# A change to a kernel

A Trainium2 kernel in raw Bass. Each change is traced through the code before it is run; then its result is given, and at the end why.

## The inputs

From the reference program:

~~~python
D_MODEL = 1024
BATCH = 1
SEQ = 512
DEPTH = 1
ATTN_HEADS = 8
HEAD_DIM = 64
ATTN_WIDTH = ATTN_HEADS * HEAD_DIM
ROT_DIM = HEAD_DIM // 4
ROPE_THETA = 500000.0
DILATED_PATTERNS = ((128, 1), (512, 4), (2048, 16))
Q_BLOCK = 128
LRU_WIDTH = D_MODEL - ATTN_WIDTH
LRU_BLOCKS = 8
LRU_BLOCK = LRU_WIDTH // LRU_BLOCKS
CONV_WIDTH = 4
LRU_C = 8.0
IN_WIDTH = 3 * ATTN_WIDTH + 2 * LRU_WIDTH
D_FF = 4 * D_MODEL
EPS = 1e-6
kernel_name = "hymba_style_rglru_dilated_attn_block"
_drawn_inputs = setup_inputs
def setup_inputs(seed: int = 0) -> dict:
    key = jax.random.key(seed)
    ks = jax.random.split(key, 20)
    f32 = jnp.float32
    nrm = lambda k, shape, scale: jax.random.normal(k, shape, f32) * scale
    gain = lambda k, shape: 1.0 + 0.02 * jax.random.normal(k, shape, f32)
    x = jax.random.normal(ks[0], (BATCH, SEQ, D_MODEL), f32)
    u = jax.random.uniform(ks[9], (DEPTH, LRU_WIDTH), f32, 0.9, 0.999)
    a0 = u ** (1.0 / LRU_C)
    lru_lambda = jnp.log(a0) - jnp.log1p(-a0)
    return {
        "x": x,
        "norm1_g": gain(ks[1], (DEPTH, D_MODEL)),
        "w_in": nrm(ks[2], (DEPTH, D_MODEL, IN_WIDTH), D_MODEL ** -0.5),
        "conv_w": nrm(ks[3], (DEPTH, CONV_WIDTH, LRU_WIDTH), CONV_WIDTH ** -0.5),
        "conv_b": nrm(ks[4], (DEPTH, LRU_WIDTH), 0.02),
        "w_rgate": nrm(ks[5], (DEPTH, LRU_BLOCKS, LRU_BLOCK, LRU_BLOCK), LRU_BLOCK ** -0.5),
        "b_rgate": nrm(ks[6], (DEPTH, LRU_BLOCKS, LRU_BLOCK), 0.02),
        "w_igate": nrm(ks[7], (DEPTH, LRU_BLOCKS, LRU_BLOCK, LRU_BLOCK), LRU_BLOCK ** -0.5),
        "b_igate": nrm(ks[8], (DEPTH, LRU_BLOCKS, LRU_BLOCK), 0.02),
        "lru_lambda": lru_lambda,
        "attn_out_g": gain(ks[10], (DEPTH, ATTN_WIDTH)),
        "lru_out_g": gain(ks[11], (DEPTH, LRU_WIDTH)),
        "w_out": nrm(ks[12], (DEPTH, D_MODEL, D_MODEL), D_MODEL ** -0.5),
        "norm2_g": gain(ks[13], (DEPTH, D_MODEL)),
        "w_mlp_up": nrm(ks[14], (DEPTH, D_MODEL, D_FF), D_MODEL ** -0.5),
        "w_mlp_down": nrm(ks[15], (DEPTH, D_FF, D_MODEL), D_FF ** -0.5),
        "final_g": gain(ks[16], (D_MODEL,)),
    }
def setup_inputs(seed=0):
    import zlib
    import numpy as np
    out = dict(_drawn_inputs(seed))
    spreads = {}
    factors = {'b_rgate': 8.0,
     'b_igate': 8.0,
     'attn_out_g': 5.121,
     'lru_out_g': 5.056,
     'norm2_g': 3.597,
     'final_g': 2.856}
    for name, (base, spread) in spreads.items():
        noise = np.random.default_rng([zlib.crc32(name.encode()), seed]).standard_normal(out[name].shape)
        drawn = base * np.exp(spread * noise) if base else spread * noise
        out[name] = __import__('jax').numpy.asarray(drawn.astype(out[name].dtype))
    for name, factor in factors.items():
        out[name] = (out[name] * factor).astype(out[name].dtype)
    return out
~~~

## The kernel

This version passes the check below. Parts that the changes do not touch are left out, as marked.

~~~python
import concourse.bass as bass
from concourse import mybir
from contextlib import ExitStack
SEQ, D_MODEL, D_FF = 512, 1024, 4096
HEADS, HEAD_DIM, ROT = 8, 64, 16
WIDTH = HEADS * HEAD_DIM
CONV_WIDTH = 4
EPS = 1e-6
P = 128
COLS = 512
TILES = SEQ // P
KB = D_MODEL // P
CB = WIDTH // P
UNIT_KB = 2
PANEL_UNITS = KB // UNIT_KB
RAW = 4
RING = 6
MLP_RING = 8
GROUP_FF = 1024
GROUPS = D_FF // GROUP_FF
PARAM_ROWS = CONV_WIDTH * CB + 5 * CB
LAG = 2
MASKED = -1e30
IN_PANELS = [("q", 0), ("xl", 3), ("gl", 4), ("k", 1), ("v", 2)]
IN_UNITS = PANEL_UNITS * len(IN_PANELS)
IN_STEPS = TILES * len(IN_PANELS)
OUT_UNITS = 2 * PANEL_UNITS
MIX_UNITS = IN_UNITS + OUT_UNITS
GROUP_UNITS = 4 * PANEL_UNITS
GROUP_STEPS = 8
ITEMS = HEADS * TILES
TURN2_PAIR = (2, 1, 2, 3)
BANKS = 4
def layer_kernel(nc, x, norm1_g, w_in, conv_w, conv_b, w_rgate, b_rgate, w_igate, b_igate, lru_lambda,
# ... lines 35 to 37 left out
    ALU, ACT, AX = mybir.AluOpType, mybir.ActivationFunctionType, mybir.AxisListType
# ... lines 39 to 43 left out
    with ctx:
        def sb(name, shape, dt=f32, stack=ctx):
            return stack.enter_context(nc.sbuf_tensor(name, shape, dt))
        def sem(name):
            return ctx.enter_context(nc.semaphore(name))
        raw = sb("raw", [P, RAW, UNIT_KB, COLS])
        w_hi = [sb(f"w_hi{s}", [P, UNIT_KB, COLS], f32r) for s in range(RING)]
        w_lo = [sb(f"w_lo{s}", [P, UNIT_KB, COLS], f32r) for s in range(RING)]
        u_hi = sb("u_hi", [P, KB, SEQ], f32r)
        u_lo = sb("u_lo", [P, KB, SEQ], f32r)
# ... lines 54 to 68 left out
        sum_sq = sb("sum_sq", [P, 4, 2 * TILES])
        mean_sq = sb("mean_sq", [P, 5, TILES])
        rstd = sb("rstd", [P, 5, TILES])
        lru_sq = sb("lru_sq", [P, TILES])
        neg_max = sb("neg_max", [P, ITEMS])
        denom = sb("denom", [P, ITEMS])
        inv_denom = sb("inv_denom", [P, ITEMS])
        N1, ATT, N2, FIN, LRU = range(5)
        mixer = ExitStack()
        first = ExitStack()
        gate_in = sb("gate_in", [P, CB, SEQ], stack=first)
        decay_a = sb("decay_a", [P, CB, SEQ], stack=first)
        gelu_g = sb("gelu_g", [P, CB, SEQ], stack=first)
        conv_in = sb("conv_in", [P, CB, SEQ + CONV_WIDTH - 1], stack=first)
        first.close()
        lru_hi = sb("lru_hi", [P, CB, SEQ], f32r, stack=mixer)
        lru_lo = sb("lru_lo", [P, CB, SEQ], f32r, stack=mixer)
        att_hi = sb("att_hi", [P, CB, SEQ], f32r, stack=mixer)
        att_lo = sb("att_lo", [P, CB, SEQ + CONV_WIDTH - 1], f32r, stack=mixer)
        hidden = sb("hidden", [P, CB, SEQ], stack=mixer)
        gate_r = sb("gate_r", [P, CB, SEQ], stack=mixer)
        qT = sb("qT", [P, CB, SEQ], stack=mixer)
        kT = sb("kT", [P, CB, SEQ], stack=mixer)
        att = sb("att", [P, 2, WIDTH], stack=mixer)
        mixer.close()
        mlp = ExitStack()
        f_hi = sb("f_hi", [P, KB, SEQ], f32r, stack=mlp)
        f_lo = sb("f_lo", [P, KB, SEQ], f32r, stack=mlp)
        sb("tail_of_att_lo", [P, CB * (CONV_WIDTH - 1) + 4], stack=mlp)
        w_hi += [sb(f"w_hi{s}", [P, UNIT_KB, COLS], f32r, stack=mlp) for s in range(RING, MLP_RING)]
        w_lo += [sb(f"w_lo{s}", [P, UNIT_KB, COLS], f32r, stack=mlp) for s in range(RING, MLP_RING)]
        normed = sb("normed", [P, 2, D_MODEL], stack=mlp)
        final_gain = sb("final_gain", [P, D_MODEL], stack=mlp)
        relu = sb("relu", [P, 2, SEQ], stack=mlp)
        f_full = sb("f_full", [P, 2, SEQ], stack=mlp)
        ctx.enter_context(mlp)
        values = gate_r
        normed1 = hidden[:, :, :].rearrange("p (b a) s -> p b (a s)", b=2)
        gate_w = prob_t[:, :, :].rearrange("p g (c d) -> p g c d", d=P)
        ps = [ctx.enter_context(nc.psum_tensor(f"ps{2 * n}{2 * n + 1}", [P, 2 * COLS], f32)) for n in range(4)]
        def bank(b, cols=COLS):
            return ps[b // 2][:, (b % 2) * COLS:(b % 2) * COLS + cols]
        x_in = [sem(f"x_in{t}") for t in range(TILES)]
        raw_in = [sem(f"raw_in{s}") for s in range(RAW)]
        gain1_in, gain2_in, final_gain_in = sem("gain1_in"), sem("gain2_in"), sem("final_gain_in")
        tables_in, param_in, gate_w_in = sem("tables_in"), sem("param_in"), sem("gate_w_in")
        out_stored = [sem(f"out_stored{b}") for b in range(2)]
        pool_step, consts_ready, gate_w_clear = sem("pool_step"), sem("consts_ready"), sem("gate_w_clear")
        hi_done, lo_done, unit_used = sem("hi_done"), sem("lo_done"), sem("unit_used")
        step_done, in_evac, out_evac = sem("step_done"), sem("in_evac"), sem("out_evac")
        sq_done, rstd_ready = sem("sq_done"), sem("rstd_ready")
        row_normed, rows_turned = sem("row_normed"), sem("rows_turned")
        u_hi_done, u_ready = sem("u_hi_done"), sem("u_ready")
        dve_step, params_turned, params_ready, decay_ready = sem("dve_step"), sem("params_turned"), sem("params_ready"), sem("decay_ready")
        exp_lam = sem("exp_lam")
        roped, qk_turned, qk_evac = sem("roped"), sem("qk_turned"), sem("qk_evac")
        conv_done, gates_done, sig_done = sem("conv_done"), sem("gates_done"), sem("sig_done")
        a_done, tanh_done, a_sq_done, ix_done = sem("a_done"), sem("tanh_done"), sem("a_sq_done"), sem("ix_done")
        root_arg, root_done, y_done = sem("root_arg"), sem("root_done"), sem("y_done")
        y_sq_done, y_sq_added, lru_hi_done, lru_ready = sem("y_sq_done"), sem("y_sq_added"), sem("lru_hi_done"), sem("lru_ready")
        lru_sum_done, lru_sum_read, lru_rstd = sem("lru_sum_done"), sem("lru_sum_read"), sem("lru_rstd")
        scores_done, max_done, exp_done = sem("scores_done"), sem("max_done"), sem("exp_done")
        prob_turned, even_evac, odd_evac, pv_done = sem("prob_turned"), sem("even_evac"), sem("odd_evac"), sem("pv_done")
        att_out, att_sq, att_gained, att_turned = sem("att_out"), sem("att_sq"), sem("att_gained"), sem("att_turned")
        att_hi_done, att_ready, att_rstd = sem("att_hi_done"), sem("att_ready"), sem("att_rstd")
        sq2_done, rstd2_ready, row2_normed, rows2_turned = sem("sq2_done"), sem("rstd2_ready"), sem("row2_normed"), sem("rows2_turned")
        u2_hi_done, u2_ready = sem("u2_hi_done"), sem("u2_ready")
        up_done, up_free, down_done, down_free = sem("up_done"), sem("up_free"), sem("down_done"), sem("down_free")
        relu_done, squared, f_hi_done, f_ready = sem("relu_done"), sem("squared"), sem("f_hi_done"), sem("f_ready")
        mlp_unit_used = sem("mlp_unit_used")
        sq3_done, rstd3_ready, final_normed = sem("sq3_done"), sem("rstd3_ready"), sem("final_normed")
        def slot_of(n):
            if n < MIX_UNITS:
                return n % RING
            m = (n - MIX_UNITS) % MLP_RING
            return RING + m if m < 2 else (MIX_UNITS + m - MLP_RING) % RING
        def wait_unit_released(eng, n):
            if n < IN_UNITS:
                panel, q = divmod(n, PANEL_UNITS)
                if q == PANEL_UNITS - 1:
                    eng.wait_ge(step_done, TILES * (panel + 1))
                else:
                    eng.wait_ge(unit_used, (PANEL_UNITS - 1) * panel + q + 1)
                return
            used = (PANEL_UNITS - 1) * len(IN_PANELS)
            half, q = divmod(n - IN_UNITS, 2)
            if q == 0:
                eng.wait_ge(unit_used, used + half + 1)
            else:
                eng.wait_ge(step_done, IN_STEPS + (4, 8, 15, 16)[half])
        def wait_split_slot(eng, n):
            if n < MIX_UNITS:
                if n >= RING:
                    wait_unit_released(eng, n - RING)
            elif n < MIX_UNITS + 2:
                eng.wait_ge(pv_done, ITEMS)
            elif n < MIX_UNITS + MLP_RING:
                wait_unit_released(eng, n - MLP_RING)
        def wait_mlp_slot(eng, i, j, q):
            i, j = (i, j - 2) if j >= 2 else (i - 1, j + 2)
            if q < PANEL_UNITS - 1:
                eng.wait_ge(mlp_unit_used, 12 * i + 3 * j + q + 1)
            elif j < 2:
                eng.wait_ge(up_done, 8 * i + 4 * j + 4)
            else:
                eng.wait_ge(down_done, 8 * i + 4 * (j - 2) + 4)
        block = ctx.enter_context(nc.Block())
        @block.sync
        def _(sp):
            def load_x(t):
                sp.dma_start(xs[:, t, :], x[0, t * P:(t + 1) * P, :]).then_inc(x_in[t], 16)
            def load_unit(n, src):
                if n >= RAW:
                    sp.wait_ge(lo_done, n - RAW + 1)
                sp.dma_start(raw[:, n % RAW, :, :], src).then_inc(raw_in[n % RAW], 16)
            def in_unit(n):
                panel, q = divmod(n, PANEL_UNITS)
                c = IN_PANELS[panel][1] * COLS
                load_unit(n, w_in_v[:, UNIT_KB * q:UNIT_KB * (q + 1), c:c + COLS])
            load_x(0)
            in_unit(0)
            in_unit(1)
            load_x(1)
            in_unit(2)
            in_unit(3)
            load_x(2)
            load_x(3)
            row = 0
            for src in (conv_w[0].rearrange("j (c p) -> (j c) p", p=P), conv_b.rearrange("a (c p) -> (a c) p", p=P),
                        lru_lambda.rearrange("a (c p) -> (a c) p", p=P),
                        b_rgate[0].rearrange("(c e) d -> c e d", e=2), b_igate[0].rearrange("(c e) d -> c e d", e=2),
                        lru_out_g.rearrange("a (c p) -> (a c) p", p=P)):
                n = CONV_WIDTH * CB if row == 0 else CB
                dst = param_rows[row:row + n, :]
                if len(src.shape) == 3:
                    dst = dst.rearrange("c (e d) -> c e d", e=2)
                sp.dma_start(dst, src).then_inc(param_in, 16)
                row += n
            for n in range(4, IN_UNITS):
                in_unit(n)
                if n == PANEL_UNITS + 2:
                    sp.wait_ge(row_normed, TILES)
                    sp.dma_start(gain[:, :], norm2_g[0:1, :].to_broadcast([P, D_MODEL])).then_inc(gain2_in, 16)
            for half in range(4):
                rows, hf = divmod(half, 2)
                for q in range(2):
                    kb = CB * (1 - rows) + UNIT_KB * q
                    load_unit(IN_UNITS + 2 * half + q, w_out_v[:, kb:kb + UNIT_KB, hf * COLS:(hf + 1) * COLS])
            def group_unit(i, j, q):
                n = GROUP_UNITS * i + MIX_UNITS + PANEL_UNITS * j + q
                sp.wait_ge(lo_done, n - RAW + 1)
                if j < 2:
                    src = w_up_v[:, UNIT_KB * q:UNIT_KB * (q + 1), bass.ds(i * GROUP_FF + j * COLS, COLS)]
                else:
                    src = w_down_v[:, bass.ds(i * KB + UNIT_KB * q, UNIT_KB), (j - 2) * COLS:(j - 1) * COLS]
                sp.dma_start(raw[:, (MIX_UNITS + PANEL_UNITS * j + q) % RAW, :, :], src)\
                  .then_inc(raw_in[(MIX_UNITS + PANEL_UNITS * j + q) % RAW], 16)
            with sp.Fori(0, GROUPS) as i:
                for j in range(4):
                    for q in range(PANEL_UNITS):
                        group_unit(i, j, q)
            sp.dma_start(final_gain[:, :], final_g.rearrange("(a n) -> a n", a=1).to_broadcast([P, D_MODEL]))\
              .then_inc(final_gain_in, 16)
            for t in range(TILES):
                sp.wait_ge(final_normed, t + 1)
                sp.dma_start(out[0, t * P:(t + 1) * P, :], normed[:, t % 2, :]).then_inc(out_stored[t % 2], 16)
            for b in range(2):
                sp.wait_ge(out_stored[b], 16 * TILES // 2)
        @block.gpsimd
        def _(pool):
            steps = [0]
            def then(ins):
                steps[0] += 1
                ins.then_inc(pool_step, 1)
                pool.wait_ge(pool_step, steps[0])
# ... lines 244 to 250 left out
            def inverse_rms(kind, t, n, total, done):
                width = D_MODEL if kind in (N1, N2, FIN) else WIDTH
                then(pool.tensor_scalar(mean_sq[:, kind, t:t + n], total, 1.0 / width, EPS, ALU.mult, ALU.add))
                pool.tensor_tensor(rstd[:, kind, t:t + n], mean_sq[:, kind, t:t + n], minus_half[:, 0:n], ALU.pow)\
                    .then_inc(done, 1)
            def add_halves(kind, t):
                then(pool.tensor_tensor(sum_sq[:, kind, t:t + 1], sum_sq[:, kind, t:t + 1],
                                        sum_sq[:, kind, TILES + t:TILES + t + 1], ALU.add))
            def rope_tile(r):
# ... lines 260 to 263 left out
                sin = rope[:, t:t + 1, ROT:ROT + half].to_broadcast([P, HEADS, half])
                pool.wait_ge(in_evac, r + 1 if r < TILES else 2 * TILES + r + 1)
                if r == 0:
                    pool.wait_ge(tables_in, 48)
# ... lines 268 to 287 left out
            def attention_tile(t):
                pool.wait_ge(att_sq, t + 1)
                then(pool.tensor_tensor(att[:, 1, :], att[:, 0, :], attn_gain[:, :], ALU.mult))
                pool.tensor_copy(att[:, 1, 0:1], att[:, 1, 0:1]).then_inc(att_gained, 1)
                inverse_rms(ATT, t, 1, sum_sq[:, ATT, t:t + 1], att_rstd)
            def norm2_tile(t):
                pool.wait_ge(sq2_done, 2 * (t + 1))
                add_halves(N2, t)
                inverse_rms(N2, t, 1, sum_sq[:, N2, t:t + 1], rstd2_ready)
# ... lines 297 to 309 left out
        def _(pe):
            def three_passes(dst, a_hi, a_lo, b_hi, b_lo, first, last):
                pe.matmul(dst, a_hi, b_hi, start=first, stop=False)
                pe.matmul(dst, a_hi, b_lo, start=False, stop=False)
                return pe.matmul(dst, a_lo, b_hi, start=False, stop=last)
            def token_major(dst, act_hi, act_lo, kb, t, n, k, first, last):
                s = slot_of(n)
                return three_passes(dst, act_hi[:, kb, t * P:(t + 1) * P], act_lo[:, kb, t * P:(t + 1) * P],
                                    w_hi[s][:, k, :], w_lo[s][:, k, :], first, last)
            def channel_major(dst, kb, m, n, k, first, last):
                s = slot_of(n)
                return three_passes(dst, w_hi[s][:, k, m * P:(m + 1) * P], w_lo[s][:, k, m * P:(m + 1) * P],
                                    u_hi[:, kb, :], u_lo[:, kb, :], first, last)
            def turn_rows2(t):
                pe.wait_ge(row2_normed, t + 1)
                if t == 2:
                    pe.wait_ge(u2_ready, 1)
                turn_rows(normed, TURN2_PAIR[t], t, rows2_turned)
            def turn_rows(src, pair, t, done):
                for kb in range(KB):
                    last = pe.transpose(ps[pair][:, kb * P:(kb + 1) * P], src[:, t % 2, kb * P:(kb + 1) * P], ident[:, :])
                last.then_inc(done, 1)
            def turn_qk(r):
                pe.wait_ge(roped, r + 1)
                if r >= 2:
                    pe.wait_ge(qk_evac, r - 1)
                for c in range(CB):
                    last = pe.transpose(bank(6 + r % 2)[:, c * P:(c + 1) * P], prob[:, r % 3, c * P:(c + 1) * P], ident[:, :])
                last.then_inc(qk_turned, 1)
            def gates(c):
                pe.wait_ge(conv_done, c + 1)
                if c == 0:
                    pe.wait_ge(gate_w_in, 64)
                else:
                    pe.wait_ge(sig_done, 2 * c)
                pe.matmul(bank(2), gate_w[:, 0, c, :], hidden[:, c, :], start=True, stop=True)
                pe.matmul(bank(3), gate_w[:, 1, c, :], hidden[:, c, :], start=True, stop=True).then_inc(gates_done, 1)
            def lru_sums():
                pe.wait_ge(y_sq_added, CB - 1)
                for t in range(TILES):
                    last = pe.matmul(bank(7)[:, t:t + 1], conv_in[:, 0, t * P:(t + 1) * P], ones[:, :], start=True, stop=True)
                last.then_inc(lru_sum_done, 1)
            def scores(i):
                t, h = divmod(i, HEADS)
                e, n = h % 2 * HEAD_DIM, (t + 1) * P
                if h == 0:
                    pe.wait_ge(qk_evac, TILES + t + 1)
                if i >= 2:
                    pe.wait_ge(max_done, i - 1)
                pe.matmul(bank(2 + i % 2, n), qT[e:e + HEAD_DIM, h // 2, t * P:(t + 1) * P],
                          kT[e:e + HEAD_DIM, h // 2, 0:n], start=True, stop=True).then_inc(scores_done, 1)
            def turn_probs(i):
                pe.wait_ge(exp_done, i + 1)
                for kt in range(i // HEADS + 1):
                    last = pe.transpose(bank(4 + i % 2)[:, kt * P:(kt + 1) * P], prob[:, i % 3, kt * P:(kt + 1) * P], ident[:, :])
                last.then_inc(prob_turned, 1)
            def weighted_values(i):
                t, h = divmod(i, HEADS)
                pe.wait_ge(odd_evac if i % 2 else even_evac, i // 2 + 1)
                if i == 0:
                    pe.wait_ge(qk_evac, 2 * TILES)
# ... lines 371 to 382 left out
            def turn_att(t):
                pe.wait_ge(att_gained, t + 1)
                for c in range(CB):
                    last = pe.transpose(bank(6 + t % 2)[:, c * P:(c + 1) * P], att[:, 1, c * P:(c + 1) * P], ident[:, :])
                last.then_inc(att_turned, 1)
            def attention_hook(k):
                if 1 <= k <= ITEMS:
                    scores(k - 1)
                if 3 <= k <= ITEMS + 2:
                    turn_probs(k - 3)
                if 4 <= k <= ITEMS + 3:
                    weighted_values(k - 4)
                if k >= 14 and (k - 14) % HEADS == 0 and (k - 14) // HEADS < TILES:
                    turn_att((k - 14) // HEADS)
            def turn_rows1(t):
                pe.wait_ge(row_normed, t + 1)
                if t >= 2:
                    pe.wait_ge(u_ready, t - 1)
                turn_rows(normed1, 1 + t % 2, t, rows_turned)
            pe.wait_ge(consts_ready, 1)
            turn_rows1(0)
            for panel, (what, _) in enumerate(IN_PANELS):
                for m in range(TILES):
# ... lines 406 to 410 left out
                    for kb in range(KB):
# ... lines 412 to 415 left out
                        if what in ("xl", "gl"):
                            last = channel_major(bank(s % 2), kb, m, n, k, kb == 0, kb == KB - 1)
                        else:
                            last = token_major(bank(s % 2), u_hi, u_lo, kb, m, n, k, kb == 0, kb == KB - 1)
                        if kb == KB - 1:
                            last.then_inc(step_done, 1)
                        elif m == TILES - 1 and k == UNIT_KB - 1:
                            last.then_inc(unit_used, 1)
                        if k == 0:
# ... lines 425 to 447 left out
            for hf in range(2):
                for t in range(TILES):
                    r = TILES * hf + t
                    if r < 2:
                        pe.wait_ge(in_evac, IN_STEPS - 1 + r)
                    else:
                        pe.wait_ge(out_evac, r - 1)
                    if r == 0:
                        pe.wait_ge(lru_ready, CB)
                    for kb in range(CB):
# ... lines 458 to 462 left out
                        if kb == CB - 1:
                            last.then_inc(step_done, 1)
                        elif t == TILES - 1 and k == UNIT_KB - 1:
                            last.then_inc(unit_used, 1)
                        if k:
                            attention_hook(16 + 2 * r + q - LAG)
            for t in range(TILES):
                pe.wait_ge(att_ready, t + 1)
                for hf in range(2):
                    r = 8 + 2 * t + hf
                    pe.wait_ge(out_evac, r - 1)
                    for kb in range(CB):
# ... lines 475 to 479 left out
                        if kb == CB - 1:
                            last.then_inc(step_done, 1)
                        elif t == TILES - 1 and k == UNIT_KB - 1:
                            last.then_inc(unit_used, 1)
                        if k:
# ... lines 485 to 487 left out
            def mlp_panel(i, j):
                for m in range(TILES):
                    step = TILES * (j % 2) + m
                    pe.wait_ge(up_free if j < 2 else down_free, 8 * i + step + 1)
                    dst = bank((0 if j < 2 else BANKS) + step % BANKS)
                    for kb in range(KB):
                        q, k = divmod(kb, UNIT_KB)
                        n = MIX_UNITS + PANEL_UNITS * j + q
                        if m == 0 and k == 0:
                            pe.wait_ge(lo_done, GROUP_UNITS * i + n + 1)
                        if j < 2:
                            last = channel_major(dst, kb, m, n, k, kb == 0, kb == KB - 1)
                        else:
                            if j == 2 and m == 0:
                                pe.wait_ge(f_ready, 8 * i + kb + 1)
                            last = token_major(dst, f_hi, f_lo, kb, m, n, k, kb == 0, kb == KB - 1)
                        if kb == KB - 1:
                            last.then_inc(up_done if j < 2 else down_done, 1)
                        elif m == TILES - 1 and k == UNIT_KB - 1:
                            last.then_inc(mlp_unit_used, 1)
            half = SEQ // 2
            for hf in range(2):
                pe.wait_ge(u2_ready, 2 * (hf + 1))
                for m in range(TILES):
                    if hf == 0 and m < 2:
                        pe.wait_ge(out_evac, 15 + m)
                    for kb in range(KB):
                        q, k = divmod(kb, UNIT_KB)
                        n = MIX_UNITS + q
                        if hf == 0 and m == 0 and k == 0:
                            pe.wait_ge(lo_done, n + 1)
# ... lines 519 to 523 left out
                        if hf == 1 and kb == KB - 1:
                            last.then_inc(up_done, 1)
                        elif hf == 1 and m == TILES - 1 and k == UNIT_KB - 1:
                            last.then_inc(mlp_unit_used, 1)
                        if hf == 0 and m in (0, 2) and kb == 3:
# ... lines 529 to 538 left out
        def _(act):
            act.dma_start(gain[:, :], norm1_g[0:1, :].to_broadcast([P, D_MODEL])).then_inc(gain1_in, 16)
            def split_hi(n):
                act.wait_ge(raw_in[n % RAW], 16 * (n // RAW + 1))
                wait_split_slot(act, n)
                act.activation(w_hi[slot_of(n)][:, :, :], raw[:, n % RAW, :, :], ACT.Copy).then_inc(hi_done, 1)
            def row_sum1(t):
                act.wait_ge(x_in[t], 16)
                if t:
                    act.wait_ge(sq_done, t)
                act.activation(gate_r[:, 0:2, :].rearrange("p a s -> p (a s)"), xs[:, t, :], ACT.Square,
                               accum_out=sum_sq[:, N1, t:t + 1]).then_inc(sq_done, 1)
            def u_hi_tile(t, turned, done):
                act.wait_ge(turned, t + 1)
                pair = 1 + t % 2 if done is u_hi_done else TURN2_PAIR[t]
                act.activation(u_hi[:, :, t * P:(t + 1) * P], ps[pair][:, :].rearrange("p (k s) -> p k s", s=P),
                               ACT.Copy).then_inc(done, 1)
            def evacuate(s):
# ... lines 557 to 559 left out
                if what in ("q", "k"):
                    r = m if what == "q" else TILES + m
                    if r >= 3:
                        act.wait_ge(qk_turned, r - 2)
                    dst = prob[:, r % 3, :]
                elif what == "xl":
                    if m == 0:
                        act.wait_ge(consts_ready, 1)
                    dst = conv_in[:, m, CONV_WIDTH - 1:]
                elif what == "gl":
                    dst = gelu_g[:, m, :]
                else:
                    if m == 0:
                        act.wait_ge(root_arg, CB)
                    dst = values[:, m, :]
                act.activation(dst, bank(s % 2), ACT.Gelu_apprx_tanh if what == "gl" else ACT.Copy).then_inc(in_evac, 1)
            def sigmoids(c):
                act.wait_ge(gates_done, c + 1)
                if c == 0:
                    act.wait_ge(params_ready, 1)
                act.activation(gate_r[:, c, :], bank(2), ACT.Sigmoid, bias=params[:, 24 + c:25 + c]).then_inc(sig_done, 1)
                act.activation(gate_in[:, c, :], bank(3), ACT.Sigmoid, bias=params[:, 28 + c:29 + c]).then_inc(sig_done, 1)
            def decays(c):
                act.wait_ge(sig_done, 2 * c + 2)
                act.activation(decay_a[:, c, :], gate_r[:, c, :], ACT.Exp, scale=decay[:, 0, c:c + 1]).then_inc(a_done, 1)
                act.activation(gate_r[:, c, :], gate_r[:, c, :], ACT.Tanh, scale=decay[:, 1, c:c + 1]).then_inc(tanh_done, 1)
            def roots(c):
                act.wait_ge(root_arg, c + 1)
                act.activation(conv_in[:, c, 0:SEQ], conv_in[:, c, 0:SEQ], ACT.Sqrt).then_inc(root_done, 1)
            def lru_output(c):
                act.wait_ge(y_done, c + 1)
                act.activation(conv_in[:, c, 0:SEQ], hidden[:, c, :], ACT.Square).then_inc(y_sq_done, 1)
            def lru_output_hi(c):
                act.wait_ge(y_done, CB)
                act.activation(lru_hi[:, c, :], hidden[:, c, :], ACT.Copy, scale=params[:, 32 + c:33 + c]).then_inc(lru_hi_done, 1)
            def exponentials(i):
                n = (i // HEADS + 1) * P
                act.wait_ge(max_done, i + 1)
                act.activation(prob[:, i % 3, 0:n], prob[:, i % 3, 0:n], ACT.Exp, bias=neg_max[:, i:i + 1], scale=-1.0,
                               accum_out=denom[:, i:i + 1]).then_inc(exp_done, 1)
            def attention_hook(k):
                if 1 <= k <= ITEMS:
                    exponentials(k - 1)
                i = k - 3
                if 0 <= i < ITEMS and i % 2 == 0:
                    n = (i // HEADS + 1) * P
                    act.wait_ge(prob_turned, i + 1)
                    if i >= 2:
                        act.wait_ge(pv_done, i - 1)
                    act.activation(prob_t[:, 0, 0:n], bank(4, n), ACT.Copy).then_inc(even_evac, 1)
                if k >= 12 and (k - 12) % HEADS == 0 and (k - 12) // HEADS < TILES:
                    t = (k - 12) // HEADS
                    act.wait_ge(att_out, t + 1)
                    if t:
                        act.wait_ge(att_turned, t)
                    act.activation(att[:, 1, :], att[:, 0, :], ACT.Square, accum_out=sum_sq[:, ATT, t:t + 1]).then_inc(att_sq, 1)
                if k >= 15 and (k - 15) % HEADS == 0 and (k - 15) // HEADS < TILES:
                    t = (k - 15) // HEADS
                    act.wait_ge(att_turned, t + 1)
                    act.activation(att_hi[:, :, t * P:(t + 1) * P], bank(6 + t % 2).rearrange("p (c s) -> p c s", s=P),
                                   ACT.Copy).then_inc(att_hi_done, 1)
            def row_sum2(t, hf):
                act.wait_ge(out_evac, 8 + 2 * t + hf + 1)
                if t:
                    act.wait_ge(sq2_done, 2 * t + hf - 1)
                act.activation(prob_t[:, hf, :], xs[:, t, hf * COLS:(hf + 1) * COLS], ACT.Square,
                               accum_out=sum_sq[:, N2, TILES * hf + t:TILES * hf + t + 1]).then_inc(sq2_done, 1)
            row_sum1(0)
            split_hi(0)
            u_hi_tile(0, rows_turned, u_hi_done)
            split_hi(1)
            row_sum1(1)
            split_hi(2)
            split_hi(3)
            u_hi_tile(1, rows_turned, u_hi_done)
            row_sum1(2)
            row_sum1(3)
            for s in range(IN_STEPS):
                panel, m = divmod(s, TILES)
                n = PANEL_UNITS * (panel + 1)
                if m == 0 and s not in (12, 16):
                    split_hi(n)
                if m == 1 and s != 17:
                    split_hi(n + 1)
                if m == 3 and s != 19:
                    split_hi(n + 2)
                    if s != 15:
                        split_hi(n + 3)
                if s == 8:
                    sigmoids(3)
                if panel == 4:
                    for q in range(4):
                        if m == 1:
                            lru_output_hi(q)
                        if m == 0 and q == 2 or m == 2 and q == 0:
                            split_hi(n + m // 2)
                        attention_hook(4 * m + q - LAG)
                if s in (1, 2):
                    u_hi_tile(s + 1, rows_turned, u_hi_done)
                evacuate(s)
                if s == 2:
                    act.wait_ge(params_ready, 1)
                    act.activation(small[:, 0, :], params[:, 20:24], ACT.Abs).then_inc(exp_lam, 1)
                    act.wait_ge(exp_lam, 1)
                    act.activation(small[:, 1, :], small[:, 0, :], ACT.Exp, scale=-1.0).then_inc(exp_lam, 1)
                if 5 <= s <= 7:
                    sigmoids(s - 5)
                if s == 11:
                    act.wait_ge(decay_ready, 1)
                    for c in range(CB):
                        decays(c)
                if s == 12:
                    split_hi(n)
                if s == 13:
                    for c in range(CB):
                        roots(c)
                if s == 15:
                    split_hi(n + 3)
                if s in (14, 15):
                    lru_output(2 * s - 28)
                    lru_output(2 * s - 27)
            for r in range(8):
                attention_hook(16 + 2 * r - LAG)
                if r in (0, 1, 2, 3, 5, 6):
                    split_hi(IN_UNITS + 2 + min(r, 4) + (r == 6))
                attention_hook(17 + 2 * r - LAG)
            for r in range(8):
                attention_hook(32 + 2 * r - LAG)
                attention_hook(33 + 2 * r - LAG)
                if r == 1:
                    act.wait_ge(pv_done, ITEMS)
                if r % 2 and r < 7:
                    row_sum2(r // 2, 0)
                    row_sum2(r // 2, 1)
                if r in (5, 6):
                    u_hi_tile(r - 5, rows2_turned, u2_hi_done)
                if 3 <= r < 7:
                    split_hi(MIX_UNITS + r - 3)
            row_sum2(3, 0)
            u_hi_tile(2, rows2_turned, u2_hi_done)
            row_sum2(3, 1)
            split_hi(MIX_UNITS + PANEL_UNITS)
            u_hi_tile(3, rows2_turned, u2_hi_done)
            split_hi(MIX_UNITS + PANEL_UNITS + 1)
            act.sem_inc(up_free, BANKS)
            def split_hi_mlp(i, j, q):
                n = MIX_UNITS + PANEL_UNITS * j + q
                act.wait_ge(raw_in[n % RAW], (16 * GROUP_UNITS // RAW) * i + 16 * (n // RAW + 1))
                wait_mlp_slot(act, i, j, q)
                act.activation(w_hi[slot_of(n)][:, :, :], raw[:, n % RAW, :, :], ACT.Copy).then_inc(hi_done, 1)
            def activate(i, u):
                act.wait_ge(up_done, 8 * i + u + 1)
                if not (isinstance(i, int) and 8 * i + u - 1 <= 0):
                    act.wait_ge(squared, 8 * i + u - 1)
                act.activation(relu[:, u % 2, :], bank(u % BANKS), ACT.Relu).then_inc(up_free, 1)
                act.wait_ge(up_free, 8 * i + u + 1 + BANKS)
                act.activation(f_hi[:, u, :], relu[:, u % 2, :], ACT.Square).then_inc(f_hi_done, 1)
            def to_up1(i, first):
                for m in range(TILES):
                    if first:
                        if m >= 2:
                            split_hi(MIX_UNITS + PANEL_UNITS + m)
                    else:
                        split_hi_mlp(i, 1, m)
                    activate(i, m)
            def to_down(i):
                for m in range(TILES):
                    split_hi_mlp(i, 2, m)
                    activate(i, TILES + m)
                for m in range(TILES):
                    split_hi_mlp(i, 3, m)
            to_up1(0, True)
            with act.Fori(0, GROUPS - 1) as i:
                to_down(i)
                for m in range(TILES):
                    split_hi_mlp(i + 1, 0, m)
                to_up1(i + 1, False)
            to_down(GROUPS - 1)
            for hf in range(2):
                for t in range(TILES):
                    act.wait_ge(down_free, BANKS + 8 * (GROUPS - 1) + TILES * hf + t + 1)
                    if TILES * hf + t >= 2:
                        act.wait_ge(sq3_done, TILES * hf + t - 1)
                    else:
                        act.wait_ge(sq2_done, 2 * TILES)
                    act.activation(prob_t[:, t % 2, :], xs[:, t, hf * COLS:(hf + 1) * COLS], ACT.Square,
                                   accum_out=sum_sq[:, FIN, TILES * hf + t:TILES * hf + t + 1]).then_inc(sq3_done, 1)
        @block.vector
        def _(dve):
            steps = [0]
            def then(ins):
                steps[0] += 1
                ins.then_inc(dve_step, 1)
                dve.wait_ge(dve_step, steps[0])
            def split_lo(n):
                dve.wait_ge(hi_done, n + 1)
                s = slot_of(n)
                dve.tensor_tensor(w_lo[s][:, :, :], raw[:, n % RAW, :, :], w_hi[s][:, :, :].bitcast(f32), ALU.subtract)\
                   .then_inc(lo_done, 1)
            def norm_rows(kind, t, dst, ready, done, free=None):
                dve.wait_ge(ready, t + 1)
                if free is not None and t >= 2:
                    dve.wait_ge(free, t - 1)
                dve.scalar_tensor_tensor(dst[:, t % 2, :], xs[:, t, :], rstd[:, kind, t:t + 1], gain[:, :],
                                         ALU.mult, ALU.mult).then_inc(done, 1)
            def u_lo_tile(t, hi, done):
                dve.wait_ge(hi, t + 1)
                pair = 1 + t % 2 if done is u_ready else TURN2_PAIR[t]
                dve.tensor_tensor(u_lo[:, :, t * P:(t + 1) * P], ps[pair][:, :].rearrange("p (k s) -> p k s", s=P),
                                  u_hi[:, :, t * P:(t + 1) * P].bitcast(f32), ALU.subtract).then_inc(done, 1)
            def softplus():
                lam, e, z, z2, poly, rl = params[:, 20:24], small[:, 1, :], small[:, 2, :], small[:, 3, :], small[:, 4, :], small[:, 5, :]
                then(dve.tensor_scalar(z, e, 2.0, None, ALU.add))
# ... lines 773 to 784 left out
            def evacuate_qk(r):
                dve.wait_ge(qk_turned, r + 1)
                t = r % TILES
                dst = qT if r < TILES else kT
                dve.tensor_copy(dst[:, :, t * P:(t + 1) * P], bank(6 + r % 2).rearrange("p (c s) -> p c s", s=P)).then_inc(qk_evac, 1)
            def conv(c):
# ... lines 791 to 799 left out
            def root_argument(c):
                dve.wait_ge(a_done, c + 1)
                dve.tensor_tensor(conv_in[:, c, 0:SEQ], decay_a[:, c, :], decay_a[:, c, :], ALU.mult).then_inc(a_sq_done, 1)
                dve.wait_ge(a_sq_done, c + 1)
                dve.wait_ge(tanh_done, c + 1)
                dve.scalar_tensor_tensor(conv_in[:, c, 0:SEQ], conv_in[:, c, 0:SEQ], 1.0, gate_r[:, c, :], ALU.add, ALU.mult)\
                   .then_inc(root_arg, 1)
            def gated_input(c):
                dve.wait_ge(sig_done, 2 * c + 2)
                dve.tensor_tensor(gate_in[:, c, :], gate_in[:, c, :], hidden[:, c, :], ALU.mult).then_inc(ix_done, 1)
            def recurrence(c):
                dve.wait_ge(root_done, c + 1)
                dve.wait_ge(ix_done, c + 1)
                then(dve.tensor_tensor(gate_in[:, c, :], gate_in[:, c, :], conv_in[:, c, 0:SEQ], ALU.mult))
                then(dve.tensor_tensor_scan(hidden[:, c, :], decay_a[:, c, :], gate_in[:, c, :], 0.0, ALU.mult, ALU.add))
                dve.tensor_tensor(hidden[:, c, :], hidden[:, c, :], gelu_g[:, c, :], ALU.mult).then_inc(y_done, 1)
            def add_squares(c):
                dve.wait_ge(y_sq_done, c + 1)
                if c > 1:
                    dve.wait_ge(y_sq_added, c - 1)
                dve.tensor_tensor(conv_in[:, 0, 0:SEQ], conv_in[:, 0, 0:SEQ], conv_in[:, c, 0:SEQ], ALU.add)\
                   .then_inc(y_sq_added, 1)
            def lru_output_lo(c):
                dve.wait_ge(lru_hi_done, c + 1)
                dve.scalar_tensor_tensor(lru_lo[:, c, :], hidden[:, c, :], params[:, 32 + c:33 + c],
                                         lru_hi[:, c, :].bitcast(f32), ALU.mult, ALU.subtract).then_inc(lru_ready, 1)
            def attention_hook(k):
                if k >= 12 and (k - 12) % HEADS == 0 and (k - 12) // HEADS < TILES:
                    t = (k - 12) // HEADS
                    dve.wait_ge(pv_done, HEADS * (t + 1))
                    if t:
                        dve.wait_ge(att_gained, t)
                    then(dve.reciprocal(inv_denom[:, HEADS * t:HEADS * (t + 1)], denom[:, HEADS * t:HEADS * (t + 1)]))
                    dve.tensor_tensor(att[:, 0, :].rearrange("p (h d) -> p h d", d=HEAD_DIM),
                                      bank(6 + t % 2).rearrange("p (h d) -> p h d", d=HEAD_DIM),
                                      inv_denom[:, HEADS * t:HEADS * (t + 1)].unsqueeze(2).to_broadcast([P, HEADS, HEAD_DIM]),
                                      ALU.mult).then_inc(att_out, 1)
                if 1 <= k <= ITEMS:
                    i = k - 1
                    t = i // HEADS
                    n = (t + 1) * P
                    dve.wait_ge(scores_done, i + 1)
                    if i == 0:
                        dve.wait_ge(tables_in, 48)
                    if i >= 3:
                        dve.wait_ge(prob_turned, i - 2)
                    dve.tensor_tensor_reduce(out=prob[:, i % 3, 0:n], in0=bank(2 + i % 2, n), in1=bias8[:, SEQ - n:SEQ],
                                             scale=-1.0 / HEAD_DIM ** 0.5, scalar=3e38, op0=ALU.add, op1=ALU.min,
                                             accum_out=neg_max[:, i:i + 1]).then_inc(max_done, 1)
                i = k - 3
                if 0 <= i < ITEMS and i % 2:
                    n = (i // HEADS + 1) * P
                    dve.wait_ge(prob_turned, i + 1)
                    if i >= 2:
                        dve.wait_ge(pv_done, i - 1)
                    dve.tensor_copy(prob_t[:, 1, 0:n], bank(5, n)).then_inc(odd_evac, 1)
                if k >= 15 and (k - 15) % HEADS == 0 and (k - 15) // HEADS < TILES:
                    t = (k - 15) // HEADS
                    dve.wait_ge(att_hi_done, t + 1)
                    dve.tensor_tensor(att_lo[:, :, t * P:(t + 1) * P], bank(6 + t % 2).rearrange("p (c s) -> p c s", s=P),
                                      att_hi[:, :, t * P:(t + 1) * P].bitcast(f32), ALU.subtract).then_inc(att_ready, 1)
            def add_output(r):
                if r < 8:
                    hf, t = divmod(r, TILES)
                    scale = rstd[:, LRU, t:t + 1]
                    if r == 0:
                        dve.wait_ge(lru_rstd, 1)
                else:
                    t, hf = divmod(r - 8, 2)
                    scale = rstd[:, ATT, t:t + 1]
# ... lines 870 to 874 left out
            norm_rows(N1, 0, normed1, rstd_ready, row_normed)
            split_lo(0)
            u_lo_tile(0, u_hi_done, u_ready)
            split_lo(1)
            norm_rows(N1, 1, normed1, rstd_ready, row_normed)
            split_lo(2)
            split_lo(3)
            u_lo_tile(1, u_hi_done, u_ready)
            norm_rows(N1, 2, normed1, rstd_ready, row_normed, rows_turned)
            norm_rows(N1, 3, normed1, rstd_ready, row_normed, rows_turned)
            for s in range(IN_STEPS):
                panel, m = divmod(s, TILES)
                n = PANEL_UNITS * (panel + 1)
                if s == 7:
                    evacuate_qk(3)
                if s in (7, 8):
                    conv(s - 5)
                if s in (1, 2):
                    u_lo_tile(s + 1, u_hi_done, u_ready)
                if m == 0 and s != 16:
                    split_lo(n)
                if m == 1 and s != 17:
                    split_lo(n + 1)
                if m == 3 and s != 19:
                    split_lo(n + 2)
                    split_lo(n + 3)
                if s == 1:
                    dve.wait_ge(params_turned, 1)
                    dve.tensor_copy(params[:, :], bank(7)[:, 0:PARAM_ROWS]).then_inc(params_ready, 1)
                if s == 3:
                    dve.wait_ge(exp_lam, 2)
                    softplus()
                if 4 <= s <= 6:
                    evacuate_qk(m)
                if s in (5, 6):
                    conv(s - 5)
                if panel == 2:
                    gated_input(m)
                if panel == 3 and m >= 1:
                    evacuate_qk(TILES + m - 1)
                if s == 12:
                    for c in range(CB):
                        root_argument(c)
                if s in (14, 15):
                    recurrence(2 * s - 28)
                    recurrence(2 * s - 27)
                if panel == 4:
                    if m == 0:
                        evacuate_qk(2 * TILES - 1)
                    for q in range(4):
                        if m == 0 and q == 2 or m == 2 and q == 0:
                            split_lo(n + m // 2)
                        if m == 2:
                            lru_output_lo(q)
                        attention_hook(4 * m + q - LAG)
                        if m == 0 and q:
                            add_squares(q)
                    if m == 1:
                        dve.wait_ge(lru_sum_done, 1)
                        dve.tensor_copy(lru_sq[:, :], bank(7)[:, 0:TILES]).then_inc(lru_sum_read, 1)
            for r in range(8):
                attention_hook(16 + 2 * r - LAG)
                if r in (0, 1, 2, 3, 5, 6):
                    split_lo(IN_UNITS + 2 + min(r, 4) + (r == 6))
                attention_hook(17 + 2 * r - LAG)
                add_output(r)
            for r in range(8):
                attention_hook(32 + 2 * r - LAG)
                attention_hook(33 + 2 * r - LAG)
                if r == 6:
                    norm_rows(N2, 2, normed, rstd2_ready, row2_normed, rows2_turned)
                add_output(8 + r)
                if r == 3:
                    dve.wait_ge(gain2_in, 16)
                if r in (3, 4):
                    norm_rows(N2, r - 3, normed, rstd2_ready, row2_normed)
                if r in (5, 6):
                    u_lo_tile(r - 5, u2_hi_done, u2_ready)
                if 3 <= r < 7:
                    split_lo(MIX_UNITS + r - 3)
            u_lo_tile(2, u2_hi_done, u2_ready)
            norm_rows(N2, 3, normed, rstd2_ready, row2_normed, rows2_turned)
            split_lo(MIX_UNITS + PANEL_UNITS)
            u_lo_tile(3, u2_hi_done, u2_ready)
            split_lo(MIX_UNITS + PANEL_UNITS + 1)
            dve.sem_inc(down_free, BANKS)
            def split_lo_mlp(i, j, q):
                n = MIX_UNITS + PANEL_UNITS * j + q
                dve.wait_ge(hi_done, GROUP_UNITS * i + n + 1)
                s = slot_of(n)
                dve.tensor_tensor(w_lo[s][:, :, :], raw[:, n % RAW, :, :], w_hi[s][:, :, :].bitcast(f32), ALU.subtract)\
                   .then_inc(lo_done, 1)
            def square(i, u):
                dve.wait_ge(up_free, 8 * i + u + 1 + BANKS)
                dve.tensor_tensor(f_full[:, u % 2, :], relu[:, u % 2, :], relu[:, u % 2, :], ALU.mult).then_inc(squared, 1)
                dve.wait_ge(squared, 8 * i + u + 1)
                dve.wait_ge(f_hi_done, 8 * i + u + 1)
                dve.tensor_tensor(f_lo[:, u, :], f_full[:, u % 2, :], f_hi[:, u, :].bitcast(f32), ALU.subtract).then_inc(f_ready, 1)
            def add_down(i, d):
                hf, t = divmod(d, TILES)
                dve.wait_ge(down_done, 8 * i + d + 1)
                part = xs[:, t, hf * COLS:(hf + 1) * COLS]
                dve.tensor_tensor(part, bank(BANKS + d % BANKS), part, ALU.add).then_inc(down_free, 1)
            def to_up1(i, first):
                for m in range(TILES):
                    if first:
                        if m >= 2:
                            split_lo(MIX_UNITS + PANEL_UNITS + m)
                    else:
                        split_lo_mlp(i, 1, m)
                    square(i, m)
            def to_down(i):
                for m in range(TILES):
                    split_lo_mlp(i, 2, m)
                    square(i, TILES + m)
                for m in range(TILES):
                    split_lo_mlp(i, 3, m)
                    add_down(i, m)
            to_up1(0, True)
            with dve.Fori(0, GROUPS - 1) as i:
                to_down(i)
                for m in range(TILES):
                    split_lo_mlp(i + 1, 0, m)
                    add_down(i, TILES + m)
                to_up1(i + 1, False)
            to_down(GROUPS - 1)
            dve.wait_ge(final_gain_in, 16)
            for t in range(TILES):
                add_down(GROUPS - 1, TILES + t)
                dve.wait_ge(rstd3_ready, t + 1)
                if t >= 2:
                    dve.wait_ge(out_stored[t % 2], 16)
                dve.scalar_tensor_tensor(normed[:, t % 2, :], xs[:, t, :], rstd[:, FIN, t:t + 1], final_gain[:, :],
                                         ALU.mult, ALU.mult).then_inc(final_normed, 1)
_INS = ["x", "norm1_g", "w_in", "conv_w", "conv_b", "w_rgate", "b_rgate", "w_igate", "b_igate", "lru_lambda",
        "attn_out_g", "lru_out_g", "w_out", "norm2_g", "w_mlp_up", "w_mlp_down", "final_g"]
def kernel(**inputs):
    import numpy as np
    import concourse.bacc as bacc
    from concourse.bass_utils import run_bass_kernel_spmd as run
    back = np.arange(P)[:, None] + (SEQ - P) - np.arange(SEQ)[None, :]
    count = sum(((back >= 0) & (back <= w) & (back % d == 0)).astype(np.float64) for w, d in ((128, 1), (512, 4), (2048, 16)))
    bias8 = np.where(count > 0, np.log(np.maximum(count, 1.0)) * HEAD_DIM ** 0.5, MASKED).astype(np.float32)
    inv_freq = np.float32(500000.0) ** (-np.arange(0, ROT, 2, dtype=np.float32) / np.float32(ROT))
    angle = np.arange(SEQ, dtype=np.float32)[:, None] * inv_freq[None, :].astype(np.float32)
    cos, sin = np.cos(angle), np.sin(angle)
    rope = np.concatenate([cos, cos, sin, sin], axis=1).astype(np.float32)
    nc = bacc.Bacc("TRN2", target_bir_lowering=False, num_devices=1)
    arrays = {f"in_{n}_dram": np.ascontiguousarray(inputs[n]) for n in _INS}
    arrays["pattern_bias_dram"], arrays["rope_dram"] = bias8, rope
    args = [nc.dram_tensor(n, a.shape, mybir.dt.from_np(a.dtype), kind="ExternalInput").ap() for n, a in arrays.items()]
    args.append(nc.dram_tensor("out_0_dram", (1, SEQ, D_MODEL), mybir.dt.float32, kind="ExternalOutput").ap())
    layer_kernel(nc, *args)
    return run(nc, [arrays], core_ids=[0]).results[0]["out_0_dram"]
~~~

## The check

Each version is built for the chip and then run in the instruction-level simulator with its race detector on. The run must end, and the outputs must be finite and agree with the reference within bounds. A version can fail by a data race, a semaphore race, a deadlock, NaN or inf, wrong values, a read of memory that it has not written, or a refusal by the build. The simulator fills memory that was never written with NaN and refuses most reads of bytes that still belong to an earlier tile. The race detector takes semaphore waits and drains, with what follows from them, as order. Queue order serves between TensorE's matmuls and transposes, except in the row-tile case below; on another engine it does not order a compute instruction's write after an earlier compute instruction's read, whatever the distance. It also counts as data races, when nothing orders them, two engines on one PSUM bank and 32-partition quadrant, reads included; two matmuls from different row tiles of one tiling mode into one bank and quadrant; and two Pool instructions in which different Q7 cores both read or both write the same 16 partitions, the cores being counted from each operand's start partition. A wait on an engine's compute instruction covers its earlier compute instructions. Most reads of SBUF or PSUM bytes last written under another tensor's name are refused, padding included.

## Change 1, to the kernel above

~~~diff
--- before.py
+++ after.py
@@ -141,7 +141,7 @@
             if n < MIX_UNITS:
                 return n % RING
             m = (n - MIX_UNITS) % MLP_RING
-            return RING + m if m < 2 else (MIX_UNITS + m - MLP_RING) % RING
+            return (MIX_UNITS + m) % RING if m < 2 else m + 4 if m < 4 else m - 4
         def wait_unit_released(eng, n):
             if n < IN_UNITS:
                 panel, q = divmod(n, PANEL_UNITS)
@@ -160,10 +160,10 @@
             if n < MIX_UNITS:
                 if n >= RING:
                     wait_unit_released(eng, n - RING)
-            elif n < MIX_UNITS + 2:
+            elif n in (MIX_UNITS + 2, MIX_UNITS + 3):
                 eng.wait_ge(pv_done, ITEMS)
             elif n < MIX_UNITS + MLP_RING:
-                wait_unit_released(eng, n - MLP_RING)
+                wait_unit_released(eng, n - RING if n < MIX_UNITS + 2 else n - MLP_RING)
         def wait_mlp_slot(eng, i, j, q):
             i, j = (i, j - 2) if j >= 2 else (i - 1, j + 2)
             if q < PANEL_UNITS - 1:
@@ -686,6 +686,8 @@
             for r in range(8):
                 attention_hook(32 + 2 * r - LAG)
                 attention_hook(33 + 2 * r - LAG)
+                if r < 2:
+                    split_hi(MIX_UNITS + r)
                 if r == 1:
                     act.wait_ge(pv_done, ITEMS)
                 if r % 2 and r < 7:
@@ -693,8 +695,8 @@
                     row_sum2(r // 2, 1)
                 if r in (5, 6):
                     u_hi_tile(r - 5, rows2_turned, u2_hi_done)
-                if 3 <= r < 7:
-                    split_hi(MIX_UNITS + r - 3)
+                if r in (3, 4):
+                    split_hi(MIX_UNITS + r - 1)
             row_sum2(3, 0)
             u_hi_tile(2, rows2_turned, u2_hi_done)
             row_sum2(3, 1)
@@ -950,8 +952,8 @@
                     norm_rows(N2, r - 3, normed, rstd2_ready, row2_normed)
                 if r in (5, 6):
                     u_lo_tile(r - 5, u2_hi_done, u2_ready)
-                if 3 <= r < 7:
-                    split_lo(MIX_UNITS + r - 3)
+                if r in (0, 1, 3, 4):
+                    split_lo(MIX_UNITS + (r if r < 2 else r - 1))
             u_lo_tile(2, u2_hi_done, u2_ready)
             norm_rows(N2, 3, normed, rstd2_ready, row2_normed, rows2_turned)
             split_lo(MIX_UNITS + PANEL_UNITS)
~~~

### Trace

1. The diff in order.
 - `slot_of`: MLP units m = 0..7 get a new map to `w_hi`/`w_lo` slots.
 - `wait_split_slot`: which of units 28..35 waits on `pv_done`, and which on a released unit (`unit_used`, `step_done`).
 - ACT second r-loop: `split_hi(MIX_UNITS + r)` is added at r = 0, 1, ahead of `act.wait_ge(pv_done, ITEMS)`.
 - ACT same loop: the four splits at r = 3..6 become `split_hi(MIX_UNITS + r - 1)` at r = 3, 4.
 - DVE second r-loop: `split_lo` moves from r = 3..6 to r = 0, 1, 3, 4.

2. Slot map. MIX_UNITS = 20 + 8 = 28. Old map for m = 0..7: 6, 7, then (20 + m) % 6 = 4, 5, 0, 1, 2, 3. New map: (28 + m) % 6 = 4, 5 for m = 0, 1; m + 4 = 6, 7 for m = 2, 3; m - 4 = 0, 1, 2, 3 for m = 4..7. This is a permutation of eight slots, all within the length-8 lists. The printed users (`split_hi`, `split_lo`, `split_hi_mlp`, `split_lo_mlp`, `token_major`, `channel_major`) all call `slot_of`. Lines 519 to 523 are left out, so how the half panel picks its slot is not visible.

3. Do the waits match the previous owners? Owners before unit 28: slot 4 held unit 22 (22 % 6 = 4), slot 5 held 23, slots 0..3 held 24..27.
 - n = 28: `wait_unit_released(22)`: divmod(2, 2) = (1, 0), so `unit_used` >= 15 + 1 + 1 = 17.
 - n = 29: unit 23, (1, 1), so `step_done` >= 20 + 8 = 28.
 - n = 30, 31: slots 6, 7, `pv_done` >= 32.
 - n = 32..35: units 24..27 in slots 0..3, giving `unit_used` 18, `step_done` 35, `unit_used` 19, `step_done` 36.
 Every wait names the unit that held the slot.

4. Does `unit_used` 17 cover the last read of unit 22? Five input panels give 15 increments. The first output loop gives one at hf = 0, t = 3, kb = 1 (unit 20) and one at hf = 1, t = 3, kb = 1 (unit 22, the 17th). Unit 23 is last read at kb = 3 of r = 7, whose increment is `step_done` 28. The Trainium skill's TensorE page states that matmuls complete in program order, so the count covers all earlier reads. The second output loop takes units 24..27, slots 0..3, so it does not touch slots 4 and 5.

5. Other accessors of slots 4 and 5. `split_lo(22)` on DVE read `w_hi[4]` and wrote `w_lo[4]`. PE must have had that result before using unit 22, and its wait lines there are left out; independently, SP's load of unit 28 waits for `lo_done` >= 28 - 4 + 1 = 25, which covers splits 0..24, and ACT waits for that load through `raw_in[0]`. So ACT's write of `w_hi[4]` follows DVE's read. For unit 29 SP waits for `lo_done` 26. DVE's new `w_lo[4]` write waits `hi_done` 29, whose ACT instruction came after the `unit_used` wait; PE's old reads are therefore ordered before it.

6. Raw staging counts. Unit 28 uses raw slot 0 and waits `raw_in[0]` >= 16 * 8 = 128; loads 0, 4, ..., 28 are eight. Unit 32 loads into the same slot only after `lo_done` 29, so no later increment can help meet the wait at 128. Unit 29 has the same form on slot 1. Units 30 and 31 load after `lo_done` 27 and 28.

7. Order of splits. ACT and DVE both took 26 and 27 at r = 5, 6 of the earlier loop. Then each does 28, 29, 30, 31 at r = 0, 1, 3, 4, then 32 and 33 after the loop, and 34, 35 in `to_up1(0, True)`. No number is skipped or repeated, so `hi_done` and `lo_done` totals still equal n + 1.

8. Can the early split block ACT at r = 0? ACT runs hooks 30 and 31 first. Exponential 30 needs `max_done` 31, which needs PE `scores(30)`, hook 31. Through r = 7 PE's printed call reaches hook 16 + 14 + 1 - 2 = 29, so hook 31 comes after r = 7 and `step_done` 28 has been issued before it. Both release counts thus need nothing from ACT's later code. The load of 28 needs only `lo_done` 25, met in the earlier r-loop at r = 2 (unit 24). Unit 29 needs 26, met at r = 3.

9. Can DVE block at r = 0? `split_lo(28)` needs `hi_done` 29. ACT reaches it after hook 31, whose demands are: `max_done` 31 (DVE hook 31, already run), `prob_turned` 29, `pv_done` 27 and `att_turned` 3. These come from PE up to hook 31. PE's `turn_probs(28)` needs `exp_done` 29, given by ACT hook 29; `weighted_values(27)` needs `odd_evac` 14, given by DVE hook 30. Nothing there needs DVE hook 32. `add_output(8)` is partly left out but precedes the split as before.

10. At r = 1, would DVE wait for ACT while ACT waits on `pv_done` 32? The last `pv_done` comes from `weighted_values(31)`, which needs `odd_evac` 16 from DVE hook 34, at DVE r = 2. DVE first passes `split_lo(29)`, needing `hi_done` 30. ACT issues `split_hi(29)` before the explicit `act.wait_ge(pv_done, ITEMS)`, and n = 29 takes the released-unit branch. Had it taken the `pv_done` branch the cycle would close; it does not. ACT hook 33 needs `prob_turned` 31 and `pv_done` 29; PE can give both, using `exp_done` 31 from ACT hook 31 and `even_evac` 15 from the same hook.

11. r = 3: ACT performs `row_sum2(1, 0)` and `(1, 1)`, needing `out_evac` 11 and 12 from DVE's `add_output(10)` and `(11)`, both before `split_lo(30)`. DVE's `norm_rows(N2, 0)` needs the row sums ACT made at r = 1. At r = 4, `split_lo(31)` follows `norm_rows(N2, 1)`, fed by ACT's r = 3 sums. ACT at r = 5 waits on `rows2_turned` 1 for `u_hi_tile(0)`; PE needs `row2_normed` 1 from DVE r = 3. No loop found. PE's printed first wait on unit 28 is `lo_done` 29, now met earlier.

12. Overlay memory. f_hi and f_lo take 32 KiB and the tail 64 bytes, so slots 6 and 7 (16 KiB in all) lie over `hidden` and `gate_r` (`values`). The first writes to slots 6 and 7 are now units 30 and 31 at r = 3, 4, the same places and the same `pv_done` 32 as units 28 and 29 had. Scores and weighted values precede that count. Slots 4 and 5 with index below RING are permanent buffers, outside the overlay, which makes the pre-`pv_done` writes at r = 0, 1 harmless.

13. Steady state. `wait_mlp_slot(i, j, q)` names the unit eight back. For (0, 2, 0): n = 36, m = 0, slot 4, previous unit 28, `mlp_unit_used` >= 1. For (0, 2, 3): m = 3, slot 7, `up_done` >= 4, the end of panel 0. For (1, 0, 0): previous (0, 2, 0), `mlp_unit_used` >= 7. For (3, 3, 3): `up_done` >= 24 + 4 + 4 = 32. The period is still eight for every slot, so these hold.

14. Weighing. Operands keep dtype and shape, and no allocation changes. The riskiest new access is ACT's write to `w_hi[4]` and `w_hi[5]` before attention has ended; `wait_unit_released(eng, n - RING ...)` closes it with 17 and 28. The riskiest new wait is `split_lo(29)`, closed by ACT issuing `split_hi(29)` ahead of its `pv_done` wait. The remaining doubt is in omitted lines. The forecast is a pass.

Verdict before the run: it passes the check (chance of passing: 94 in 100).

### Result

The version passed the check.

## Why change 1 passed

A near version deadlocked:

~~~text
DeadlockException: Deadlock detected!
simulate(): machine quiescent with 53 timeline(s) still parked — deadlock:
  core 0 I-1558: parked on SemWait { wait: SyncWait { sync_type: semaphore, id: 161, ant_name: Some("odd_evac"), wait_mode: sem_ge_imm, wait_value: Some(16), wait_reg: None }, receive_overhead_ns: 29 }
  core 0 I-3018: parked on SemWait { wait: SyncWait { sync_type: semaphore, id: 162, ant_name: Some("pv_done"), wait_mode: sem_ge_imm, wait_value: Some(32), wait_reg: None }, receive_overhead_ns: 4 }
  core 0 I-3760: parked on SemWait { wait: SyncWait { sync_type: semaphore, id: 119, ant_name: Some("hi_done"), wait_mode: sem_ge_imm, wait_valu
~~~

From that version to this one:

~~~diff
--- before.py
+++ after.py
@@ -687,4 +687,6 @@
                 attention_hook(32 + 2 * r - LAG)
                 attention_hook(33 + 2 * r - LAG)
+                if r < 2:
+                    split_hi(MIX_UNITS + r)
                 if r == 1:
                     act.wait_ge(pv_done, ITEMS)
@@ -694,6 +696,6 @@
                 if r in (5, 6):
                     u_hi_tile(r - 5, rows2_turned, u2_hi_done)
-                if r in (0, 1, 3, 4):
-                    split_hi(MIX_UNITS + (0, 1, 0, 2, 3)[r])
+                if r in (3, 4):
+                    split_hi(MIX_UNITS + r - 1)
             row_sum2(3, 0)
             u_hi_tile(2, rows2_turned, u2_hi_done)
@@ -952,5 +954,5 @@
                     u_lo_tile(r - 5, u2_hi_done, u2_ready)
                 if r in (0, 1, 3, 4):
-                    split_lo(MIX_UNITS + (0, 1, 0, 2, 3)[r])
+                    split_lo(MIX_UNITS + (r if r < 2 else r - 1))
             u_lo_tile(2, u2_hi_done, u2_ready)
             norm_rows(N2, 3, normed, rstd2_ready, row2_normed, rows2_turned)
~~~

The easiest break is ACT's r = 1. The explicit `act.wait_ge(pv_done, ITEMS)` needs 32, and DVE supplies its last ingredient only at r = 2: hook 34 copies i = 31 and raises `odd_evac` to 16. Before that, DVE at r = 1 issues `split_lo` for unit 29, which waits `hi_done` 30. The lines `if r < 2:` / `split_hi(MIX_UNITS + r)` stand ahead of the `pv_done` wait, so ACT gives `hi_done` 30 first.

In the near version ACT split unit 29 at the end of r = 1, after the wait. The loop closed: ACT on `pv_done` 32, PE on `odd_evac` 16, DVE on `hi_done`. The message shows these three; its `hi_done` value is cut off, so 30 is likely. DVE's edited expression yields 0, 1, 2, 3 at r = 0, 1, 3, 4 in both versions, so only the ACT placement differs.

The early writes are safe because units 28 and 29 go to slots 4 and 5, allocated outside the overlay, and wait for `unit_used` 17 and `step_done` 28. The deciding rule comes from the code: a wait on an engine's stream holds back every later instruction there, including one that another engine needs to meet that wait.

On a chip. No chip run of this version is shown, and a pass in the simulator leaves that open.

The trace in hindsight. The forecast was right. Step 10 decided it: it found the chain from `pv_done` 32 through `odd_evac` 16 to DVE r = 2, and closed it with ACT issuing the split of unit 29 before the explicit wait. The near run confirms that chain. Steps 3, 4, 6, 8 and 13 recount to the same values: 17, 28, 18, 35, 19, 36; 128; 25 and 26; 1, 4, 7 and 32. Step 8's placing of PE hook 31 after r = 7 leans partly on left-out lines, as do steps 2 and 5 on how PE uses the slots, and steps 9 and 11 on `add_output`. The pass settles those doubts for the simulator's check only.

To carry over. When a split or other producer is moved earlier across paired engine loops, check that it stands ahead of every wait on its own engine whose fulfilment needs the consumer engine to get past that producer; the same trip number in both loops does not suffice.
